# A change to a kernel

A Trainium2 kernel in raw Bass. Each change is traced through the code before it is run; then its result is given, and at the end why.

## The inputs

From the reference program:

~~~python
D_MODEL = 1024
BATCH = 1
SEQ = 1024
DEPTH = 1
HEAD_DIM = 64
N_HEADS = 4
BRANCH_W = N_HEADS * HEAD_DIM
N_BRANCH = 4
Q_BLOCK = 128
CMP_BLOCK = 32
SEL_BLOCK = 64
SEL_TOPK = 16
NSA_WINDOW = 512
SWA_WINDOW = 128
SWA_KV_HEADS = 2
RET_CHUNK = 128
RMS_EPS = 1e-6
LN_EPS = 1e-5
NEG_INF = -1e30
TINY = 1e-30
FORCED_SCORE = 1e4
IN_WIDTHS = (
    BRANCH_W, 6 * HEAD_DIM, 3 * N_HEADS, BRANCH_W,
    BRANCH_W, SWA_KV_HEADS * HEAD_DIM, SWA_KV_HEADS * HEAD_DIM, BRANCH_W,
    BRANCH_W, BRANCH_W, BRANCH_W, BRANCH_W,
    BRANCH_W, BRANCH_W, BRANCH_W, BRANCH_W,
)
IN_W = sum(IN_WIDTHS)
IN_OFFSETS = tuple(int(v) for v in np.cumsum(IN_WIDTHS)[:-1])
D_MIX = D_MODEL
D_CONF = D_MIX // 4
D_ATT = D_MIX // 4
D_SC = D_MIX // 4
D_POOL = D_MIX - D_CONF - D_ATT - D_SC
N_ATT_HEADS = D_ATT // HEAD_DIM
CONF_KERNEL = 31
SC_KERNEL = 3
POOL_WINDOWS = (2, 4, 8, 16)
N_POOL_GROUPS = len(POOL_WINDOWS)
POOL_GROUP_DIM = D_POOL // N_POOL_GROUPS
D_FF = 4 * D_MODEL
def setup_inputs(seed=0):
    out = dict(first_inputs(seed))
    for name, value in second_inputs(seed + 1).items():
        if name != "x":
            out[name + "_2"] = value
    return out
def setup_inputs(seed=0):
    import zlib
    import numpy as np
    out = dict(_drawn_inputs(seed))
    spreads = {}
    factors = {'b_ada': 3.53,
     'norm_g': 3.641,
     'cmp_pos': 8.0,
     'sink': 200.0,
     'b_forget_2': 8.0,
     'conf_ln_g_2': 3.643,
     'conf_ln_b_2': 21.35,
     'pool_scale_2': 2.775,
     'g_ple_pre_2': 5.764}
    for name, (base, spread) in spreads.items():
        noise = np.random.default_rng([zlib.crc32(name.encode()), seed]).standard_normal(out[name].shape)
        drawn = base * np.exp(spread * noise) if base else spread * noise
        out[name] = jnp.asarray(drawn.astype(out[name].dtype))
    for name, factor in factors.items():
        out[name] = (out[name] * factor).astype(out[name].dtype)
    return out
~~~

## The kernel

This version passes the check below. Parts that the changes do not touch are left out, as marked.

~~~python
from contextlib import ExitStack
import numpy as np
import concourse.bass as bass
from concourse import mybir
ALU = mybir.AluOpType
ACT = mybir.ActivationFunctionType
F32 = mybir.dt.float32
F32R = mybir.dt.float32r
BF16 = mybir.dt.bfloat16
I32 = mybir.dt.int32
AX = mybir.AxisListType.X
P = 128
S = 1024
D = 1024
NC = D // P
NB = S // P
H = 4
DH = 64
BW = H * DH
HALF = 512
FF = 4 * D
NCMP = S // 32
TINY = 1e-30
NEG = -1e30
SLOPES = [2.0 ** (-8.0 * (h + 1) / H) for h in range(H)]
# ... lines 26 to 32 left out
NGATE = 3 * H
# ... lines 34 to 65 left out
BLOCK_OFF = [P * int(v) for v in np.cumsum([0] + BLOCK_LEN)]
PARTS = {"F": 8, "M": 10, "D": 8}
def dense_part_events(names):
    return [("dense", INDEX[n], part) for n in names for part in range(PARTS[BLOCKS[INDEX[n]][0]])]
def last_part(ev):
    return ev[2] == PARTS[BLOCKS[ev[1]][0]] - 1
def weight(ev):
    if ev[0] == "soft":
        u, first, n = ev[1:]
# ... lines 75 to 81 stand in the diff
    out, done, passed = [], 0, 0.0
    for n, ev in enumerate(dense):
        out.append(ev)
        while done < len(steps) and passed + weight(steps[done]) / 2 <= (n + 1) * total / len(dense):
            passed += weight(steps[done])
            out.append(steps[done])
            done += 1
    return out + steps[done:]
def unit(u):
    ph, r = ("SWA", "SEL", "WIN", "FGT")[u // 32], u % 32
    if ph == "FGT":
        h, i = r // NB, r % NB
    else:
        h, i = 2 * (r // 16) + r % 2, r % 16 // 2
    lo = {"SWA": max(0, i - 1), "SEL": 0, "WIN": max(0, i - 4), "FGT": 0}[ph]
    return ph, h, i, lo, i + 1 - lo
KTILE = [{"SWA": unit(u)[1] // 2, "SEL": 0, "WIN": 1, "FGT": unit(u)[1] // 2}[unit(u)[0]] for u in range(128)]
KSPLITS = [u for u in range(128) if u == 0 or (unit(u)[0], KTILE[u]) != (unit(u - 1)[0], KTILE[u - 1])]
QKEY = [(unit(u)[0], unit(u)[1] // 2, unit(u)[2]) for u in range(128)]
QFIRST = [u for u in range(128) if u == 0 or QKEY[u] != QKEY[u - 1]]
QLAST = [u - 1 for u in QFIRST[1:]] + [127]
# ... lines 103 to 108 stand in the diff
STICK = [(h, half, j) for h in range(H) for half in range(2) for j in range(4 * half + 3, -1, -1)]
STICK_DIAG = [j * P >= half * HALF for _, half, j in STICK]
DIAG_COUNT = [int(v) for v in np.cumsum(STICK_DIAG)]
def stick_q0(s):
    _, half, j = STICK[s]
    return max(0, j * P - half * HALF)
def soft_events(first, n):
    out = []
    for u in range(first, first + n + 3):
        if u < first + n and u in KSPLITS:
            out.append(("ksplit", u))
        out.append(("soft", u, first, n))
# ... lines 121 to 127 left out
def list_timeline():
# ... lines 129 to 131 left out
        ev = dense_part_events([br + "z0", br + "z1"])
# ... lines 133 to 137 left out
    ret = [("ret", n) for n in range(NB + 1)] + [("retnorm",)]
# ... lines 139 to 146 left out
    tl += spread(dense_part_events(merge_names("C")),
                 [ev for s in range(5) for ev in (("cmp", s), ("pause",), ("pause",))]
# ... lines 149 to 175 left out
    for ev in TIMELINE:
# ... lines 177 to 195 left out
def table_layout():
    at, out = 0, {}
    for name, n in [("dist", S), ("ident", P), ("strict", P), ("tri", P), ("negones", P), ("ones", P),
                    ("up", P), ("low", P), ("cdist", NB * NCMP), ("cmask", NB * NCMP), ("gc", 2),
# ... lines 200 to 215 left out
def build(nc, xT, pT, wstream, wada, vecs, tables, rtables, cw1, cw2, wpw, wpool, out):
    with ExitStack() as ctx:
# ... lines 218 to 223 left out
        def sem(name):
            return ctx.enter_context(nc.semaphore(name))
# ... lines 226 to 238 left out
        rst = at("rst", 125, [P, NB, 2, DH])
        cb = at("cb", 121, [P, S])
        ct = at("ct", 125, [P, S])
        cu = at("cu", 129, [P, 2, S])
        ytok = at("ytok", 137, [P, NB, BW])
# ... lines 244 to 246 left out
        sq8 = at("sq8", 145, [P, NB, BW])
        sring = [sbuf[0], sbuf[1], pbuf[0]]
# ... lines 249 to 256 left out
        brv = at("brv", 177, [P, 2, NB, P])
        dq = at("dq", 64, [P, 2, S])
        dk = at("dk", 72, [P, 2, S])
        dv = at("dv", 80, [P, 2, NB, P])
        dt_ = at("dt", 88, [P, 2, NB, P])
# ... lines 262 to 281 left out
        def small(name, shape, dt=F32):
            n = int(np.prod(shape[1:])) * (2 if dt == BF16 else 4)
            t = at(name, small_at[0], shape, dt)
            small_at[0] += (n + 31) // 32 * 32 / 1024
            return t
        vec = small("vec", [P, NVEC])
        identb = small("identb", [P, P], BF16)
        upb = small("upb", [P, P], BF16)
        lowb = small("lowb", [P, P], BF16)
        csil = small("csil", [P, 8])
        mod = small("mod", [P, 24])
        gmul = small("gmul", [P, 8])
        nsink = small("nsink", [P, 4])
        fgp = small("fgp", [P, 8])
        nmx = small("nmx", [P, 4])
# ... lines 297 to 302 stand in the diff
        kct = small("kct", [P, NCMP])
        vc4 = small("vc4", [P, DH])
        hsil = small("hsil", [DH, 5 * NCMP])
        assert base + small_at[0] * 1024 <= 229344, small_at[0]
        cw2s = at("cw2s", 185, [DH, CMP_W2])
        wpws = at("wpws", 186, [P, 2, BW])
        wpls = at("wpls", 188, [P, 2, P])
        def t_(name, a=0, n=None):
            o, w = TABLES[name]
            return tab[:, o + a:o + (w if n is None else a + n)]
# ... lines 313 to 316 left out
        ps4 = psum("ps4", [P, S])
        ps6 = psum("ps6", [P, HALF])
        ps7 = psum("ps7", [P, HALF])
        psb = [ps4[:, 0:HALF], ps4[:, HALF:S]]
        skz = [psb[0], psb[1], ps6]
        res_dram = nc.dram_tensor("res_dram", [P, NC, S], F32, kind="Internal").ap()
        small_in, x_in, raw_in, rtab_in = (sem(n) for n in ("small_in", "x_in", "raw_in", "rtab_in"))
        ada_in = [[sem("ada_in%d%d" % (i, half)) for half in range(2)] for i in range(3)]
        cmp_in, xres_in, res_out, res_in, p_in, pw_in, out_done = (
            sem(n) for n in ("cmp_in", "xres_in", "res_out", "res_in", "p_in", "pw_in", "out_done"))
        x_lo2, pq_done, pq_used, tq_done, tq_added, n2_t, res_odd, turned = (
            sem(n) for n in ("x_lo2", "pq_done", "pq_used", "tq_done", "tq_added", "n2_t", "res_odd", "turned"))
        w_hi, w_lo, tile_done = sem("w_hi"), sem("w_lo"), sem("tile_done")
        slot_free = [sem("slot_free0"), sem("slot_free1")]
        x_hi, x_lo, x_src = sem("x_hi"), sem("x_lo"), sem("x_src")
        y_src, y_hi, y_lo = sem("y_src"), sem("y_hi"), sem("y_lo")
        u_src, u_hi, u_lo = sem("u_src"), sem("u_hi"), sem("u_lo")
        prod_done, sum_done = sem("prod_done"), sem("sum_done")
        csil_done, mod_mm, mod_done, masks_done = sem("csil_done"), sem("mod_mm"), sem("mod_done"), sem("masks_done")
        chunk_ready, sq_done, sq_added, nsum, nstd, nrstd = (
            sem(n) for n in ("chunk_ready", "sq_done", "sq_added", "nsum", "nstd", "nrstd"))
        dve_chain, act_chain, pool_chain = sem("dve_chain"), sem("act_chain"), sem("pool_chain")
        s_scores, s_biased, s_negmax, s_exp, s_pt, s_ptsb, s_out, s_norm, s_esk = (
            sem(n) for n in ("s_scores", "s_biased", "s_negmax", "s_exp", "s_pt", "s_ptsb", "s_out", "s_norm", "s_esk"))
        r_s, r_st, r_qx, r_state, r_o, r_y, r_sq, r_var, ret_done = (
            sem(n) for n in ("r_s", "r_st", "r_qx", "r_state", "r_o", "r_y", "r_sq", "r_var", "ret_done"))
        k_z, k_abs, k_log, k_sp, k_sum, k_r, k_a, k_mask, k_o, k_y = (
            sem(n) for n in ("k_z", "k_abs", "k_log", "k_sp", "k_sum", "k_r", "k_a", "k_mask", "k_o", "k_y"))
        c_pos, c_h, c_hs, c_kv, c_kvs, c_s, c_sb, c_e, c_p, c_t, c_tb, c_o, c_y = (
            sem("c_%s" % n) for n in ("pos", "h", "hs", "kv", "kvs", "s", "sb", "e", "p", "t", "tb", "o", "y"))
        f_x, f_abs, f_log, f_c, f_ct, f_ci, f_bc, f_cb = (
            sem("f_%s" % n) for n in ("x", "abs", "log", "c", "ct", "ci", "bc", "cb"))
        conf_done, m_mean, m_cent, m_sq, m_var, m_std, m_hat, m_silu, m_pw, m_pool, m_pool_in, sc_done, pl_in, pl_done = (
# ... lines 350 to 357 stand in the diff
        def wait_evacuated(eng, name, extra=0):
            g = TILE[name] + extra
            eng.wait_ge(slot_free[g % 2], g // 2 + 1)
        def wait_tile(eng, g):
            eng.wait_ge(tile_done, g + 1)
        def wait_split(eng, v, k):
# ... lines 364 to 383 left out
        def query_ids(u, first, count):
            ids = [QID[v] for v in ((u, u + 1) if u == first else (u + 1,)) if v < first + count and v in QFIRST]
            return ids
        def q_parts(m):
            ring = qpf if QKEY[QFIRST[m]][0] == "FGT" else qp
# ... lines 389 to 446 left out
        def _(pe):
            mm_ = nc.tensor.matmul
            order = [0]
            def ordered(ins):
                order[0] += 1
                ins.then_inc(pe_order, 1)
# ... lines 453 to 456 left out
            def three(outs, k_w, k_x, b, hi, lo, first, last):
                for j, (w, x) in enumerate(((whi, hi), (whi, lo), (wlo, hi))):
                    for half in range(2):
                        o = mm_(outs[:, half * HALF:(half + 1) * HALF], w[b % 2][:, k_w, :],
                                x[:, k_x, half * HALF:(half + 1) * HALF],
                                start=first and j == 0, stop=last and j == 2)
# ... lines 463 to 506 left out
            def turn(name):
# ... lines 508 to 512 left out
                for tb in range(NB):
                    o = nc.tensor.transpose(slot[g % 2][:, tb * rows:(tb + 1) * rows], z[0:rows, tb * P:(tb + 1) * P],
                                            t_("ident")[0:rows, 0:rows])
                o.then_inc(tile_done, 1)
            def ytrans(g, n):
                wait_slot(g)
                for tb in range(NB):
                    o = nc.tensor.transpose(slot[g % 2][:, tb * P:(tb + 1) * P], ytok[:, tb, n * P:(n + 1) * P],
                                            t_("ident"))
                o.then_inc(tile_done, 1)
            def column_sum(k, acc, added, n):
                pe.wait_ge(added, n)
                pe.wait_ge(nstd, k)
                for half in range(2):
                    o = mm_(psb[half], t_("ones"), acc[:, half * HALF:(half + 1) * HALF], start=True, stop=True)
                o.then_inc(nsum, 1)
            def chunk_sums(k, j):
                if k:
                    pe.wait_ge(nstd, k)
                for n in range(NC):
                    pe.wait_ge(pq_done, 8 * j + n + 1)
                    for half in range(2):
                        o = mm_(psb[half], t_("ones"), sbuf[n % 2][:, half * HALF:(half + 1) * HALF],
# ... lines 536 to 539 left out
            def retention(n):
                if n < NB:
# ... lines 542 to 554 left out
                    if n >= 1:
                        pe.wait_ge(r_state, min(n, NB - 1))
                    if n < NB - 1:
# ... lines 558 to 582 left out
            def transposes(m, bi):
                nb = unit(m)[4]
                done = BATCH_END[m] - batches(m) + bi
                if done >= 1:
                    pe.wait_ge(s_ptsb, done)
                for c in range(4 * bi, min(nb, 4 * bi + 4)):
                    o = nc.tensor.transpose(ps6[:, (c - 4 * bi) * P:(c - 4 * bi + 1) * P],
                                            sring[m % 3][:, c * P:(c + 1) * P], t_("ident"))
                o.then_inc(s_pt, 1)
            def soft(u, first, count):
                m = u - 3
                if first <= m < first + count:
                    ph, h, i, lo, nb = unit(m)
                    pe.wait_ge(s_ptsb, BATCH_END[m])
# ... lines 597 to 600 left out
                    for c in range(nb):
                        if ph == "SWA":
                            v = brv[:, 0, lo + c, DH * (h // 2):DH * (h // 2) + DH]
# ... lines 604 to 610 left out
                    o.then_inc(s_out, 1)
                m = u - 2
                if first <= m < first + count:
                    pe.wait_ge(s_exp, m + 1)
                    transposes(m, 0)
                if u < first + count:
                    ph, h, i, lo, nb = unit(u)
# ... lines 618 to 627 left out
                    if u >= 1:
                        pe.wait_ge(s_biased, u)
                    r0 = DH * (h % 2)
                    pe.wait_ge(kl_done, sum(k <= u for k in KSPLITS))
                    pe.wait_ge(ql_done, QID[u] + 1)
# ... lines 633 to 646 left out
                    o.then_inc(s_scores, 1)
# ... lines 648 to 650 left out
            def stick(s):
# ... lines 652 to 665 left out
                if 2 <= s < NSTICK + 2:
# ... lines 667 to 669 left out
                    first = j == 4 * half + 3
# ... lines 671 to 752 left out
            def modulation(t):
                pe.wait_ge(ada_acc, {1: 1, 0: 2, 2: 3}[t])
# ... lines 755 to 761 left out
            for ev in TIMELINE:
# ... lines 763 to 782 left out
                elif ev[0] == "soft":
                    if ev[2] == U_FGT and ev[1] < U_FGT + NFGT and unit(ev[1])[2] == 0:
# ... lines 785 to 788 left out
                        pe.wait_ge(s_biased, ev[1])
# ... lines 790 to 793 left out
                        pe.wait_ge(f_cb, h + 1)
# ... lines 795 to 848 left out
        def _(act):
# ... lines 850 to 870 left out
            def std(k):
                act.wait_ge(nsum, k + 1)
                if k:
                    act.wait_ge(napplied, k)
                nc.scalar.activation(pbuf[1][:], ps4[:], ACT.Sqrt, bias=t_("eps6"), scale=1.0 / D).then_inc(nstd, 1)
            def evacuate(b):
# ... lines 877 to 888 left out
                elif name[0] in "DBCAE" and name[1] in "vtg":
# ... lines 890 to 898 left out
                    elif br == "C":
                        act.wait_ge(s_scores, NSWA)
# ... lines 901 to 910 left out
                elif name[0] in "DBCA" and name[1] == "z":
# ... lines 912 to 917 left out
                    else:
                        act.wait_ge(s_scores, U_FGT)
# ... lines 920 to 938 left out
                elif name == "Ef":
# ... lines 940 to 943 left out
                    nc.scalar.activation(cb[0:4, :], cb[0:4, :], ACT.Exp, scale=-1.0).then_inc(act_chain, 1)
                    act.wait_ge(act_chain, NSTICK + 1)
                    nc.scalar.activation(cb[0:4, :], cb[0:4, :], ACT.Ln, bias=1.0).then_inc(f_log, 1)
# ... lines 947 to 996 left out
            def soft(u, first, count):
                m = u - 2
                if first <= m < first + count:
                    nb = unit(m)[4]
                    if m >= 1:
                        act.wait_ge(s_out, m)
                    for bi in range(batches(m)):
                        act.wait_ge(s_pt, BATCH_END[m] - batches(m) + bi + 1)
# ... lines 1005 to 1007 left out
                if u < first + count:
                    ph, h, i, lo, nb = unit(u)
                    act.wait_ge(s_negmax, u + 1)
                    if ph == "SWA":
                        nc.scalar.activation(esk[:, u % 4:u % 4 + 1], v_("sink", h, 1), ACT.Exp,
                                             bias=nmx[:, u % 4:u % 4 + 1]).then_inc(s_esk, 1)
                    w = nb * P
                    nc.scalar.activation(sring[u % 3][:, 0:w], sring[u % 3][:, 0:w], ACT.Exp,
                                         bias=nmx[:, u % 4:u % 4 + 1],
                                         accum_out=den[:, u % 4:u % 4 + 1]).then_inc(s_exp, 1)
# ... lines 1018 to 1038 left out
            for ev in TIMELINE:
# ... lines 1040 to 1055 left out
                elif ev[0] == "soft":
                    if ev[2] == U_FGT and ev[1] < U_FGT + NFGT and unit(ev[1])[2] == 0:
                        h = unit(ev[1])[1]
                        act.wait_ge(f_bc, h + 1)
                        nc.scalar.activation(cb[:], ps4[:], ACT.Copy).then_inc(f_cb, 1)
                    for m in query_ids(*ev[1:]):
                        ph, t, i = QKEY[QFIRST[m]]
                        wait_evacuated(act, {"SWA": "B", "FGT": "E"}.get(ph, "A") + "q%d" % t)
                        if m >= 2:
                            act.wait_ge(s_scores, QLAST[m - 2] + 1)
                        nc.scalar.activation(q_parts(m)[0], brq[:, t, i * P:(i + 1) * P], ACT.Copy
                                             ).then_inc(qh_done, 1)
                    soft(ev[1], ev[2], ev[3])
                elif ev[0] == "ksplit":
                    u = ev[1]
                    ph, t = unit(u)[0], KTILE[u]
                    wait_evacuated(act, {"SWA": "B", "FGT": "E"}.get(ph, "A") + "k%d" % t)
                    if ph == "FGT":
                        act.wait_ge(res_out, 16 * NC)
                    else:
                        act.wait_ge(y_lo, 2 if ph == "SWA" else 6)
                    if u:
                        act.wait_ge(s_scores, u)
                    nc.scalar.activation((khif if ph == "FGT" else khi)[:], brk[:, t, :], ACT.Copy
                                         ).then_inc(kh_done, 1)
# ... lines 1081 to 1100 left out
                elif ev[0] == "fprep":
                    act.wait_ge(f_ct, 1)
                    nc.scalar.activation(flat(ci), ps7[:, 0:4 * NB], ACT.Copy).then_inc(f_ci, 1)
# ... lines 1104 to 1114 left out
                elif ev[0] == "norm2":
                    std(1)
                    act.wait_ge(n2_t, 1)
                    nc.scalar.activation(pbuf[0][:], pbuf[0][:], ACT.Sqrt, bias=t_("eps6"),
# ... lines 1119 to 1145 left out
                elif ev[0] == "mix":
                    wait_tile(act, LAST_USE[3])
                    act.wait_ge(sc_done, 2)
                    for t in range(2):
                        split_wide(4 + t, scy[:, t, :])
                    for t in range(2):
                        act.wait_ge(mix_src, 1 + t)
                        split_wide(2 + t, pbuf[t][:])
                    for t in range(2):
                        act.wait_ge(mix_src, 3 + t)
# ... lines 1156 to 1161 left out
                    nc.scalar.activation(sx[:], ps4[:], ACT.Sqrt, bias=t_("eps6"), scale=1.0 / BW).then_inc(m_std, 1)
# ... lines 1163 to 1166 left out
                    for t in range(2):
                        act.wait_ge(mix_src, 5 + t)
                        split_wide(t, cu[:, t, :])
        @block.gpsimd
        def _(pool):
            tt = nc.gpsimd.tensor_tensor
            def split_weights(b):
                n = BLOCK_LEN[b]
                pool.wait_ge(w_hi, b + 1)
                tt(flat(wlo[b % 2])[:, 0:n], raw[:, 0:n], flat(whi[b % 2])[:, 0:n].bitcast(F32),
                   ALU.subtract).then_inc(w_lo, 1)
            def split_wide(v, pos, k, src):
                if pos % 2:
                    pool.wait_ge(x_hi, 8 * v + pos + 1)
                    tt(xlo[:, k, :], src, xhi[:, k, :].bitcast(F32), ALU.subtract).then_inc(x_lo, 1)
            def add_square(j, n):
                if n:
# ... lines 1184 to 1186 left out
                    tt(pbuf[0][:], pbuf[0][:], sbuf[n % 2][:], ALU.add).then_inc(sq_added, 1)
            def split_narrow(n, src):
                pool.wait_ge(y_hi, n + 1)
                tt(ylo[:, n % 2, :], src, yhi[:, n % 2, :].bitcast(F32), ALU.subtract).then_inc(y_lo, 1)
            def add_residual(k):
                for n in range(1, NC, 2):
# ... lines 1193 to 1195 left out
                    tt(res[:, n, :], res[:, n, :], mm[:, n, :], ALU.add).then_inc(res_odd, 1)
            chain = [0]
            def link(ins):
                chain[0] += 1
                ins.then_inc(pool_chain, 1)
                pool.wait_ge(pool_chain, chain[0])
            def window_sums(t):
# ... lines 1203 to 1210 left out
                for step in range(1 + 2 * t + 1):
                    last = step == 2 * t + 1
                    sh = 1 << step
                    dst = zs[step % 2]
                    link(nc.gpsimd.tensor_copy(dst[:, 0:sh], src[:, 0:sh]))
                    ins = tt(dst[:, sh:S], src[:, sh:S], src[:, 0:S - sh], ALU.add)
                    if last:
                        ins.then_inc(pl_in, 1)
                    else:
                        link(ins)
                    src = dst
            split_weights(0)
            for ev in TIMELINE:
                if ev[0] == "dense":
# ... lines 1225 to 1227 left out
                    if last_part(ev):
                        if name[0] in "BCA" and name[1] == "m":
                            r, n = BRANCHES.index(name[0]), int(name[2])
                            wait_evacuated(pool, name, 1)
                            tt(mm[:, n, :], mm[:, n, :], zs[0][:], ALU.add).then_inc(sum_done, 1)
                        elif name[0] == "o":
                            n = int(name[1])
                            add_square(0, n)
                            if n:
# ... lines 1237 to 1239 left out
                                tt(acc2[:], acc2[:], sqr2[n % 2][:], ALU.add).then_inc(tq_added, 1)
                        elif name[0] == "x":
                            add_square(1, int(name[1]))
                        elif name[0] == "u":
                            e, n = (int(v) for v in name[1:].split("_"))
                            pool.wait_ge(u_hi, UPS * e + n + 1)
                            tt(ulo[:, n, :], tbuf[n % 2][:], uhi[:, n, :].bitcast(F32), ALU.subtract
# ... lines 1247 to 1254 left out
                elif ev[0] == "soft":
                    for m in query_ids(*ev[1:]):
                        _, t, i = QKEY[QFIRST[m]]
                        q_h, q_l = q_parts(m)
                        pool.wait_ge(qh_done, m + 1)
                        tt(q_l, brq[:, t, i * P:(i + 1) * P], q_h.bitcast(F32), ALU.subtract).then_inc(ql_done, 1)
                elif ev[0] == "ret" and 1 <= ev[1] < NB:
                    n = ev[1]
                    if n == 1:
# ... lines 1264 to 1266 left out
                        pool.wait_ge(napplied, 1)
# ... lines 1268 to 1271 left out
                elif ev[0] == "stick":
# ... lines 1273 to 1280 left out
                    if 0 <= m < NSTICK:
# ... lines 1282 to 1295 left out
                        tt(skl[(m + 1) % 2][:, c0:HALF], skl[m % 2][:, c0:HALF], skt[m % 4][:, c0:HALF],
                           ALU.add).then_inc(k_sum, 1)
# ... lines 1298 to 1317 left out
        def _(dve):
            v = nc.vector
            chain = [0]
            def link(ins):
                chain[0] += 1
                ins.then_inc(dve_chain, 1)
                dve.wait_ge(dve_chain, chain[0])
            def rstd(k):
                dve.wait_ge(nstd, k + 1)
                link(v.reciprocal(pbuf[1][:], pbuf[1][:]))
# ... lines 1328 to 1330 left out
            def add_residual(k, j, post):
                rstd(k)
                if j == 0:
                    dve.wait_ge(res_in, 16 * NC)
                for n in range(NC):
                    scaled(mm[:, n, :], mm[:, n, :], v_(post, n, 1), t_ready)
                    if n % 2 == 0:
                        dve.wait_ge(t_ready, 8 * j + n + 1)
                        v.tensor_tensor(res[:, n, :], res[:, n, :], mm[:, n, :], ALU.add).then_inc(res_added, 1)
            def applied(k, s_, n):
# ... lines 1341 to 1347 stand in the diff
                v.tensor_copy(dst, slot[g % 2][:]).then_inc(slot_free[g % 2], 1)
            def evacuate(b):
                kind, name = BLOCKS[b]
                g = TILE[name]
                if name[0] in "DBCA" and name[1] == "m":
                    r, n = BRANCHES.index(name[0]), int(name[2])
                    wait_tile(dve, g + 1)
# ... lines 1355 to 1358 left out
                elif name[0] == "o":
# ... lines 1360 to 1362 left out
                    v.scalar_tensor_tensor(out=mm[:, n, :], in0=slot[g % 2][:], scalar=mod[:, 16 + n:17 + n],
                                           in1=mm[:, n, :], op0=ALU.mult, op1=ALU.add).then_inc(slot_free[g % 2], 1)
                elif name == "Ef":
                    wait_evacuated(dve, "Ef")
                    v.tensor_scalar(cb[0:4, :].bitcast(I32), ct[0:4, :].bitcast(I32), 0x7FFFFFFF, None,
# ... lines 1368 to 1370 left out
                    link(v.scalar_tensor_tensor(out=pbuf[0][0:4, :], in0=ct[0:4, :], scalar=0.0, in1=cb[0:4, :],
                                                op0=ALU.min, op1=ALU.subtract))
                    v.tensor_tensor_scan(ct[0:4, :], pbuf[1][0:4, :], pbuf[0][0:4, :], 0.0, ALU.mult, ALU.add
# ... lines 1374 to 1379 left out
                elif name in ("Esc0", "Esc1"):
# ... lines 1381 to 1383 left out
                    if t:
                        dve.wait_ge(sc_done, 1)
# ... lines 1386 to 1388 left out
                    for k in (1, 0):
                        sh = 2 - k
                        link(v.scalar_tensor_tensor(out=scy[:, t, sh:S], in0=su[:, 0:S - sh],
                                                    scalar=v_("sc", 3 * t + k, 1), in1=scy[:, t, sh:S],
                                                    op0=ALU.mult, op1=ALU.add))
                elif name in ("Esb0", "Esb1"):
                    t = int(name[3])
                    wait_tile(dve, g)
# ... lines 1397 to 1403 stand in the diff
                    dve.wait_ge(pl_in, t + 1)
                    for r0, z in ((0, zs[0]), (DH, zs[1])):
                        rr = slice(r0, r0 + DH)
                        link(v.scalar_tensor_tensor(out=ply[rr, t, 16:S], in0=z[rr, 16:S],
                                                    scalar=t_("invw", t, 1)[rr, :], in1=vv[rr, 16:S],
                                                    op0=ALU.mult, op1=ALU.subtract))
                        link(v.tensor_tensor(ply[rr, t, 0:16], z[rr, 0:16], t_("invc", 16 * t, 16)[rr, :], ALU.mult))
                        ins = v.tensor_tensor(ply[rr, t, 0:16], ply[rr, t, 0:16], vv[rr, 0:16], ALU.subtract)
                        if r0:
                            ins.then_inc(pl_done, 1)
                        else:
                            link(ins)
# ... lines 1416 to 1424 left out
                elif name[0] == "d":
                    e, m = (int(w) for w in name[1:].split("_"))
                    for t in range(2):
                        n, gg = 2 * m + t, g + t
                        if e:
# ... lines 1430 to 1432 left out
                            v.tensor_tensor(mm[:, n, :], slot[gg % 2][:], mm[:, n, :], ALU.add
# ... lines 1434 to 1442 left out
            def turn(name):
                g, t = TILE["turned " + name], int(name[2])
                wait_tile(dve, g)
                if name[1] == "v":
                    dst = (dv if name[0] == "D" else brv)[:, t, :, :].rearrange("p b n -> p (b n)")
                    ins = v.tensor_copy(dst, slot[g % 2][:])
                elif name[1] == "t":
                    dve.wait_ge(rtab_in, 16)
                    ins = v.tensor_tensor(dt_[:, t, :, :], slot[g % 2][:].rearrange("p (b n) -> p b n", b=NB),
                                          zt[:, t, :].unsqueeze(1).to_broadcast([P, NB, P]), ALU.mult)
                else:
                    ins = v.tensor_copy(flat(gates), slot[g % 2][:, 0:NB * NGATE])
                ins.then_inc(slot_free[g % 2], 1)
            def split_wide(v_, pos, k, src):
                if pos % 2 == 0:
# ... lines 1458 to 1504 stand in the diff
                    dve.wait_ge(k_z, s + 1)
                    if s >= 4:
                        dve.wait_ge(k_r, s - 3)
                        dve.wait_ge(k_sum, s - 3)
                    v.tensor_scalar(skt[s % 4][:, c0:HALF].bitcast(I32), skz[s % 3][:, c0:HALF].bitcast(I32),
                                    0x7FFFFFFF, None, ALU.bitwise_and).then_inc(k_abs, 1)
                if 1 <= s <= NSTICK:
# ... lines 1512 to 1515 left out
                    ins = v.scalar_tensor_tensor(out=t[:, c0:HALF], in0=skz[m % 3][:, c0:HALF], scalar=0.0,
                                                 in1=t[:, c0:HALF], op0=ALU.max, op1=ALU.add)
                    if STICK_DIAG[m]:
                        link(ins)
                        ins = v.tensor_tensor(t[:, c0:c0 + P], t[:, c0:c0 + P], t_("strict"), ALU.mult)
                    ins.then_inc(k_sp, 1)
                if s >= 3 and STICK[s - 3][1:] == (1, 0):
# ... lines 1523 to 1526 left out
                    v.tensor_copy(ytok[:, :, h * DH:(h + 1) * DH],
                                  ps7[:].rearrange("p (b d) -> p b d", b=NB)).then_inc(k_y, 1)
            def retention(n):
                if n < NB:
# ... lines 1531 to 1536 left out
                    if n < NB - 1:
                        for t in range(2):
                            u = ps6[:, t * DH:(t + 1) * DH]
                            if n == 0:
                                ins = v.tensor_copy(rst[:, 1, t, :], u)
                            else:
                                if t == 0:
                                    dve.wait_ge(r_state, n)
                                ins = v.scalar_tensor_tensor(out=rst[:, n + 1, t, :], in0=rst[:, n, t, :],
                                                             scalar=t_("gc", t, 1), in1=u,
                                                             op0=ALU.mult, op1=ALU.add)
                            if t == 0:
                                link(ins)
                            else:
                                ins.then_inc(r_state, 1)
# ... lines 1552 to 1555 left out
            def retention_norm():
# ... lines 1557 to 1560 left out
                dve.wait_ge(r_y, NB)
                link(v.tensor_reduce(st32[:, 0, :], y, AX, ALU.add))
                link(v.tensor_scalar(st32[:, 0, :], st32[:, 0, :], -1.0 / DH, None, ALU.mult))
                link(v.tensor_tensor(y, y, wide_(st32[:, 0, :]), ALU.add))
                link(v.tensor_tensor(sq, y, y, ALU.mult))
                v.tensor_reduce(st32[:, 1, :], sq, AX, ALU.add).then_inc(r_var, 1)
                dve.wait_ge(r_sq, 1)
                link(v.reciprocal(st32[:, 3, :], st32[:, 2, :]))
                v.tensor_tensor(y, y, wide_(st32[:, 3, :]), ALU.mult).then_inc(ret_done, 1)
            def compress(s):
                if s == 0:
                    wait_evacuated(dve, "Acmp")
                    z = acmp[:].rearrange("p (c l) -> p c l", l=32)
                    v.tensor_tensor(z, z, v_("pos").unsqueeze(1).to_broadcast([P, NCMP, 32]), ALU.add
                                    ).then_inc(c_pos, 1)
                elif s == 2:
# ... lines 1577 to 1580 left out
                    w = NB * NCMP
                    for h in range(H):
                        link(v.scalar_tensor_tensor(out=sbuf[0][:, h * w:(h + 1) * w], in0=t_("cdist"),
                                                    scalar=SLOPES[h], in1=ps4[:, h * w:(h + 1) * w],
                                                    op0=ALU.mult, op1=ALU.add))
                    link(v.tensor_reduce(st32[:, 0, :], s3, AX, ALU.max, negate=True))
                    v.tensor_tensor(s3, s3, wide_(st32[:, 0, :]), ALU.add).then_inc(c_sb, 1)
                    dve.wait_ge(c_e, 1)
                    s4 = sbuf[0][:].rearrange("p (h w) -> p h w", h=H)
                    link(v.tensor_tensor(s4, s4, t_("cmask").unsqueeze(1).to_broadcast([P, H, w]), ALU.mult))
                    link(v.tensor_reduce(st32[:, 1, :], s3, AX, ALU.add))
                    link(v.tensor_scalar(st32[:, 1, :], st32[:, 1, :], TINY, None, ALU.max))
                    link(v.reciprocal(st32[:, 2, :], st32[:, 1, :]))
                    v.tensor_tensor(s3, s3, wide_(st32[:, 2, :]), ALU.mult).then_inc(c_p, 1)
                elif s == 4:
                    wait_evacuated(dve, "turned Ag1")
                    wait_tile(dve, TILE["yC1"])
                    for h in range(H):
                        dve.wait_ge(c_o, h + 1)
                        v.tensor_tensor(ytok[:, :, h * DH:(h + 1) * DH], ps7[:].rearrange("p (b d) -> p b d", b=NB),
                                        gates[:, :, 3 * h:3 * h + 1].to_broadcast([P, NB, DH]), ALU.mult
                                        ).then_inc(c_y, 1)
            dve.wait_ge(small_in, 32)
# ... lines 1604 to 1610 stand in the diff
                    for cols, src, loaded in parts:
                        dve.wait_ge(ada_in[t][loaded], 16)
                        dst = ada_sum[t][:, cols]
                        if kc == 0:
                            ins = v.tensor_scalar(dst, src, csil[:, 0:1], None, ALU.mult)
                        else:
                            ins = v.scalar_tensor_tensor(out=dst, in0=src, scalar=csil[:, kc:kc + 1], in1=dst,
                                                         op0=ALU.mult, op1=ALU.add)
                        if kc == 7 and (cols.stop == D):
                            ins.then_inc(ada_acc, 1)
                        else:
                            link(ins)
# ... lines 1623 to 1627 left out
            link(v.tensor_tensor(mod[:, 0:16], ps6[:, 0:16], v_("b_ada", 0, 16), ALU.add))
            link(v.tensor_scalar(gmul[:], mod[:, 8:16], 1.0, None, ALU.add))
            v.tensor_tensor(gmul[:], gmul[:], v_("norm_g"), ALU.mult).then_inc(mod_done, 1)
            for ev in TIMELINE:
# ... lines 1632 to 1642 left out
                elif ev[0] == "gate_mod":
# ... lines 1644 to 1646 left out
                    v.tensor_tensor(mod[:, 16:24], ps6[:, 16:24], v_("b_ada", 16, 8), ALU.add).then_inc(mod_done, 1)
# ... lines 1648 to 1651 left out
                elif ev[0] == "ksplit":
                    u = ev[1]
                    dve.wait_ge(kh_done, KSPLITS.index(u) + 1)
                    v.tensor_tensor(brkl[:, KTILE[u], :], brk[:, KTILE[u], :],
                                    (khif if u >= U_FGT else khi)[:].bitcast(F32), ALU.subtract
                                    ).then_inc(kl_done, 1)
# ... lines 1658 to 1663 left out
                elif ev[0] == "conv":
# ... lines 1665 to 1670 left out
                    if k < 30:
                        ins = v.scalar_tensor_tensor(out=cacc[:, t, sh:S], in0=cu[:, t, 0:S - sh], scalar=w,
                                                     in1=cacc[:, t, sh:S], op0=ALU.mult, op1=ALU.add)
                        if k < 29:
                            link(ins)
                        else:
                            ins.then_inc(conf_done, 1)
                elif ev[0] == "norm1":
                    rstd(0)
                    dve.wait_ge(mod_done, 1)
                    for n in range(NC + 1):
                        if n < NC:
                            link(v.scalar_tensor_tensor(out=mm[:, n, :], in0=mm[:, n, :], scalar=gmul[:, n:n + 1],
                                                        in1=pbuf[1][:], op0=ALU.mult, op1=ALU.mult))
                            v.tensor_scalar(mm[:, n, :], mm[:, n, :], mod[:, n:n + 1], None, ALU.add
# ... lines 1686 to 1692 left out
                elif ev[0] == "norm2":
                    rstd(1)
                    dve.wait_ge(nsum, 3)
                    link(v.tensor_tensor(pbuf[0][:], ps4[:], pbuf[1][:], ALU.mult))
                    v.tensor_tensor(pbuf[0][:], pbuf[0][:], pbuf[1][:], ALU.mult).then_inc(n2_t, 1)
                    dve.wait_ge(nstd, 3)
                    link(v.reciprocal(pbuf[0][:], pbuf[0][:]))
# ... lines 1700 to 1724 left out
                elif ev[0] == "norm5":
                    add_residual(7, 2, "g_ple_post")
                elif ev[0] == "mix":
                    split_wide(3, 0, 4, scy[:, 0, :])
                    dve.wait_ge(s_norm, 128)
                    for t in range(2):
                        g = TILE["yE%d" % t]
# ... lines 1732 to 1745 stand in the diff
                        v.scalar_tensor_tensor(out=cacc[:, t, :], in0=ps4[:], scalar=-1.0 / BW, in1=cacc[:, t, :],
                                               op0=ALU.mult, op1=ALU.add).then_inc(m_cent, 1)
                    dve.wait_ge(m_std, 1)
                    link(v.reciprocal(sx[:], sx[:]))
                    for t in range(2):
                        v.tensor_tensor(cacc[:, t, :], cacc[:, t, :], sx[:], ALU.mult).then_inc(m_hat, 1)
                    for t in range(2):
# ... lines 1753 to 1759 stand in the diff
    p = np.arange(P)[:, None]
    def put(name, value):
        o, w = TABLES[name]
        t[:, o:o + w] = value
    j = np.arange(S)[None, :]
    rel = j - p - (S - P)
    put("dist", np.where(rel <= 0, rel, -1e32))
# ... lines 1767 to 1774 left out
    i = np.arange(NB * NCMP)[None, :]
    dist = (i // NCMP) * P + p - 32 * (i % NCMP) - 31
    put("cdist", np.where(dist >= 0, -dist, -1e32))
    put("cmask", dist >= 0)
# ... lines 1779 to 1816 left out
        elif name in ("Bk0", "Bk1"):
# ... lines 1818 to 1827 left out
        elif name[0] in "ox":
# ... lines 1829 to 1900 left out
~~~

## The check

Each version is built for the chip and then run in the instruction-level simulator with its race detector on. The run must end, and the outputs must be finite and agree with the reference within bounds. A version can fail by a data race, a semaphore race, a deadlock, NaN or inf, wrong values, a read of memory that it has not written, or a refusal by the build. The simulator fills memory that was never written with NaN and refuses most reads of bytes that still belong to an earlier tile.

## Change 1, to the kernel above

~~~diff
--- before.py
+++ after.py
@@ -75,7 +75,7 @@
         return 1.5 + sum(0.5 * unit(v)[4] for v in (u, u - 2) if first <= v < first + n)
     if ev[0] == "stick" and ev[1] < NSTICK:
         return 1.0 + (HALF - stick_q0(ev[1])) / P
-    return 2.0
+    return 5.0 if ev[0] == "pause" else 2.0
 NTAPS_EARLY = 40
 def spread(dense, steps):
     total = sum(weight(ev) for ev in steps)
@@ -103,6 +103,8 @@
 QID = [int(np.searchsorted(QFIRST, u, side="right")) - 1 for u in range(128)]
 def batches(u):
     return -(-unit(u)[4] // 4)
+FAC_STEPS = [2 if unit(u)[0] == "FGT" else 3 for u in range(128)]
+FAC_END = [int(v) for v in np.cumsum(FAC_STEPS)]
 BATCH_END = [int(v) for v in np.cumsum([batches(u) for u in range(128)])]
 NRET, NSTICK, NSWA, NSEL, NWIN, NFGT = NB, H * 12, 32, 32, 32, 32
 U_SWA, U_SEL, U_WIN, U_FGT = 0, 32, 64, 96
@@ -297,6 +299,7 @@
         den = small("den", [P, 4])
         esk = small("esk", [P, 4])
         fac = small("fac", [P, 4])
+        token = small("token", [P, 2])
         gates = small("gates", [P, NB, 12])
         st32 = small("st32", [P, 4, 32])
         ci = small("ci", [P, NB, 4])
@@ -350,8 +353,8 @@
             sem(n) for n in ("conf_done", "m_mean", "m_cent", "m_sq", "m_var", "m_std", "m_hat", "m_silu", "m_pw",
                              "m_pool", "m_pool_in", "sc_done", "pl_in", "pl_done"))
         pe_order = sem("pe_order")
-        kh_done, kl_done, qh_done, ql_done, ada_acc = (
-            sem(n) for n in ("kh_done", "kl_done", "qh_done", "ql_done", "ada_acc"))
+        kh_done, kl_done, qh_done, ql_done, ada_acc, s_fac = (
+            sem(n) for n in ("kh_done", "kl_done", "qh_done", "ql_done", "ada_acc", "s_fac"))
         res_added, t_ready, napplied, mix_src, m_pw_in = (
             sem(n) for n in ("res_added", "t_ready", "napplied", "mix_src", "m_pw_in"))
         nblocks = len(BLOCKS)
@@ -1341,7 +1344,7 @@
                 dve.wait_ge(s_, n)
                 if k:
                     dve.wait_ge(napplied, k)
-                v.tensor_copy(fac[:, 0:1], fac[:, 1:2]).then_inc(napplied, 1)
+                v.tensor_copy(token[:, 0:1], token[:, 1:2]).then_inc(napplied, 1)
             def copy_out(name, dst, extra=0):
                 g = TILE[name] + extra
                 wait_tile(dve, g)
@@ -1397,7 +1400,7 @@
                     v.tensor_tensor(scy[:, t, :], slot[g % 2][:], scy[:, t, :], ALU.mult
                                     ).then_inc(slot_free[g % 2], 1)
                     wait_evacuated(dve, name)
-                    v.tensor_copy(fac[:, 0:1], fac[:, 1:2]).then_inc(sc_done, 1)
+                    v.tensor_copy(token[:, 0:1], token[:, 1:2]).then_inc(sc_done, 1)
                 elif name in ("Ep0", "Ep1"):
                     t = int(name[2])
                     vv = (sx, su)[t]
@@ -1458,47 +1461,64 @@
                     dve.wait_ge(x_hi, 8 * v_ + pos + 1)
                     v.tensor_tensor(xlo[:, k, :], src, xhi[:, k, :].bitcast(F32), ALU.subtract).then_inc(x_lo2, 1)
             def soft(u, first, count):
-                if u < first + count:
-                    ph, h, i, lo, nb = unit(u)
-                    w = nb * P
-                    dve.wait_ge(s_scores, u + 1)
-                    if u >= 3:
-                        dve.wait_ge(s_pt, BATCH_END[u - 3])
-                    if ph == "FGT":
-                        dve.wait_ge(f_cb, h + 1)
-                        v.scalar_tensor_tensor(out=sring[u % 3][:, 0:w], in0=ps4[:, 0:w], scalar=ci[:, i, h:h + 1],
-                                               in1=cb[:, 0:w], op0=ALU.add, op1=ALU.subtract).then_inc(s_biased, 1)
-                    else:
-                        o = (NB - 1 - i + lo) * P
-                        v.scalar_tensor_tensor(out=sring[u % 3][:, 0:w], in0=t_("dist", o, w), scalar=SLOPES[h],
-                                               in1=ps4[:, 0:w], op0=ALU.mult, op1=ALU.add).then_inc(s_biased, 1)
-                    dve.wait_ge(s_biased, u + 1)
-                    nm = nmx[:, u % 4:u % 4 + 1]
-                    ins = v.tensor_reduce(nm, sring[u % 3][:, 0:w], AX, ALU.max, negate=True)
-                    if ph == "SWA":
-                        link(ins)
-                        ins = v.tensor_tensor(nm, nm, nsink[:, h:h + 1], ALU.min)
-                    ins.then_inc(s_negmax, 1)
                 m = u - 3
                 if first <= m < first + count:
                     ph, h, i, lo, nb = unit(m)
-                    dve.wait_ge(s_out, m + 1)
-                    d, f = den[:, m % 4:m % 4 + 1], fac[:, m % 4:m % 4 + 1]
-                    if ph == "SWA":
-                        link(v.tensor_tensor(d, d, esk[:, m % 4:m % 4 + 1], ALU.add))
-                    link(v.tensor_scalar(d, d, TINY, None, ALU.max))
-                    link(v.reciprocal(f, d))
+                    f = fac[:, m % 4:m % 4 + 1]
                     y = ytok[:, i, h * DH:(h + 1) * DH]
                     o = ps7[:, 0:DH]
+                    dve.wait_ge(s_out, m + 1)
+                    dve.wait_ge(s_fac, FAC_END[m])
                     if ph in ("SEL", "WIN"):
-                        gi = 3 * h + (1 if ph == "SEL" else 2)
-                        link(v.tensor_tensor(f, f, gates[:, i, gi:gi + 1], ALU.mult))
                         v.scalar_tensor_tensor(out=y, in0=o, scalar=f, in1=y, op0=ALU.mult, op1=ALU.add
                                                ).then_inc(s_norm, 1)
                     else:
                         if m == first:
                             wait_tile(dve, TILE["yD1" if ph == "SWA" else "yA1"])
                         v.tensor_scalar(y, o, f, None, ALU.mult).then_inc(s_norm, 1)
+                m = u - 2
+                nsteps = FAC_STEPS[m] if first <= m < first + count else 0
+                def factor(step):
+                    ph, h, i, lo, nb = unit(m)
+                    d, f = den[:, m % 4:m % 4 + 1], fac[:, m % 4:m % 4 + 1]
+                    if step == 0:
+                        dve.wait_ge(s_exp, m + 1)
+                    else:
+                        dve.wait_ge(s_fac, FAC_END[m] - nsteps + step)
+                    if ph == "SWA" and step == 0:
+                        v.tensor_tensor(d, d, esk[:, m % 4:m % 4 + 1], ALU.add).then_inc(s_fac, 1)
+                    elif step == (1 if ph == "SWA" else 0):
+                        v.tensor_scalar(d, d, TINY, None, ALU.max).then_inc(s_fac, 1)
+                    elif step == (2 if ph == "SWA" else 1):
+                        v.reciprocal(f, d).then_inc(s_fac, 1)
+                    else:
+                        gi = 3 * h + (1 if ph == "SEL" else 2)
+                        v.tensor_tensor(f, f, gates[:, i, gi:gi + 1], ALU.mult).then_inc(s_fac, 1)
+                if u < first + count:
+                    uph, uh, ui, ulo_, unb = unit(u)
+                    w = unb * P
+                    dve.wait_ge(s_scores, u + 1)
+                    if u >= 3:
+                        dve.wait_ge(s_pt, BATCH_END[u - 3])
+                    if uph == "FGT":
+                        dve.wait_ge(f_cb, uh + 1)
+                        v.scalar_tensor_tensor(out=sring[u % 3][:, 0:w], in0=ps4[:, 0:w], scalar=ci[:, ui, uh:uh + 1],
+                                               in1=cb[:, 0:w], op0=ALU.add, op1=ALU.subtract).then_inc(s_biased, 1)
+                    else:
+                        o = (NB - 1 - ui + ulo_) * P
+                        v.scalar_tensor_tensor(out=sring[u % 3][:, 0:w], in0=t_("dist", o, w), scalar=SLOPES[uh],
+                                               in1=ps4[:, 0:w], op0=ALU.mult, op1=ALU.add).then_inc(s_biased, 1)
+                    if nsteps:
+                        factor(0)
+                    dve.wait_ge(s_biased, u + 1)
+                    nm = nmx[:, u % 4:u % 4 + 1]
+                    ins = v.tensor_reduce(nm, sring[u % 3][:, 0:w], AX, ALU.max, negate=True)
+                    if uph == "SWA":
+                        link(ins)
+                        ins = v.tensor_tensor(nm, nm, nsink[:, uh:uh + 1], ALU.min)
+                    ins.then_inc(s_negmax, 1)
+                for step in range(1 if u < first + count else 0, nsteps):
+                    factor(step)
             def stick(s):
                 if s < NSTICK:
                     c0 = stick_q0(s)
@@ -1604,7 +1624,7 @@
             link(v.tensor_copy(identb[:], t_("ident")))
             link(v.tensor_copy(upb[:], t_("up")))
             link(v.tensor_copy(lowb[:], t_("low")))
-            link(v.memset(fac[:], 1.0))
+            link(v.memset(token[:], 1.0))
             v.tensor_scalar(nsink[:], v_("sink"), -1.0, None, ALU.mult).then_inc(masks_done, 1)
             def ada_products(t, tiles):
                 for kc, parts in enumerate(tiles):
@@ -1732,14 +1752,14 @@
                         wait_tile(dve, g)
                         v.tensor_copy(pbuf[t][:], slot[g % 2][:]).then_inc(slot_free[g % 2], 1)
                         wait_evacuated(dve, "yE%d" % t)
-                        v.tensor_copy(fac[:, 0:1], fac[:, 1:2]).then_inc(mix_src, 1)
+                        v.tensor_copy(token[:, 0:1], token[:, 1:2]).then_inc(mix_src, 1)
                     split_wide(3, 2, 2, pbuf[0][:])
                     for t in range(2):
                         dve.wait_ge(m_pool, t + 1)
                         v.tensor_scalar(ply[:, t, :], ps4[:], v_("pool_scale", t, 1), None, ALU.mult
                                         ).then_inc(m_pool_in, 1)
                         dve.wait_ge(m_pool_in, t + 1)
-                        v.tensor_copy(fac[:, 0:1], fac[:, 1:2]).then_inc(mix_src, 1)
+                        v.tensor_copy(token[:, 0:1], token[:, 1:2]).then_inc(mix_src, 1)
                     split_wide(3, 4, 6, ply[:, 0, :])
                     dve.wait_ge(m_mean, 1)
                     for t in range(2):
@@ -1753,7 +1773,7 @@
                         dve.wait_ge(m_pw, t + 1)
                         v.tensor_copy(cu[:, t, :], ps4[:]).then_inc(m_pw_in, 1)
                         dve.wait_ge(m_pw_in, t + 1)
-                        v.tensor_copy(fac[:, 0:1], fac[:, 1:2]).then_inc(mix_src, 1)
+                        v.tensor_copy(token[:, 0:1], token[:, 1:2]).then_inc(mix_src, 1)
                     split_wide(3, 6, 0, cu[:, 0, :])
 def tables():
     t = np.zeros((P, NTABLE), np.float32)
~~~

### Trace

1. The hunks in order.
   - `weight`: a `pause` event weighs 5.0 instead of 2.0. This touches only the interleaving in `spread`.
   - `FAC_STEPS` and `FAC_END`: count tables for units 0..127.
   - `token`: a new [P, 2] F32 SBUF buffer.
   - `s_fac`: a new semaphore.
   - `applied`, the `sc_done` copy and the three `mix_src` copies: `fac` becomes `token`.
   - `soft` on the Vector engine: normalisation of u-3 moves ahead of the bias of u. The factor work (`den`, `esk`, `fac`, `gates`) moves from u-3 to u-2 and uses `s_fac` instead of `dve_chain`.
   - The opening memset initialises `token`, no longer `fac`.

2. Pause weight. The printed spread has five `cmp` and ten `pause` events. The old total of these events is 30. The new total of these events is 60. Does a shifted `cmp 4` reach `wait_tile(dve, TILE["yC1"])` before TensorE can make that tile? The contents of `merge_names` and the rest of the call are left out, so the exact position of `yC1` is not visible. All engines walk the same `TIMELINE`, so a uniform shift keeps them consistent.

3. Step counts. SWA runs add, max, reciprocal: 3. SEL and WIN run max, reciprocal, gate multiply: 3. FGT runs max, reciprocal: 2. `FAC_STEPS` gives 3, 3, 3, 2. `FAC_END[0]`=3, `FAC_END[95]`=288, `FAC_END[96]`=290, `FAC_END[127]`=352. In `factor`, the SWA branches match steps 0, 1, 2. The others match max at 0, reciprocal at 1 and gate at 2, and FGT never reaches the `else`.

4. First trips, first=0.
   - u=0 and u=1: m is negative, so `nsteps` is 0 and no negative index is read.
   - u=2: m=0. Bias 2 is issued, `factor(0)` waits `s_exp` >= 1 and raises `s_fac` to 1. The negmax pair follows, then step 1 waits 3-3+1=1 and step 2 waits 2, ending at 3.
   - u=3: normalisation of 0 waits `s_out` >= 1 and `s_fac` >= 3, then `factor(0)` of unit 1 raises to 4.
   
   Middle, u=99 in FGT, if the segment starts at 96: normalisation of 96 waits 290. Unit 97 then goes to 292, with step 1 waiting 292-2+1=291.
   
   Last: u=129 has m=127 and runs both steps from `range(0, 2)`, because `u < first + count` is false. At u=130, m=128 fails the range test before `FAC_STEPS[m]` is evaluated, and normalisation of 127 waits 352.

5. Can different increments meet an `s_fac` wait? All increments come from the Vector engine. Each step above 0 waits for the step before. Step 0 of unit u-2 has no such wait, but normalisation of u-3 has already waited for `FAC_END[u-3]` in the same call. At a segment's start, the previous segment's final call did that. The counts cannot be met out of turn.

6. Does the Python closure read the wrong unit? `factor` reads the enclosing `m` and `nsteps`, both last assigned for u-2, and unpacks `ph, h, i` locally. The bias code uses `uph, uh, ui, ulo_, unb`, so the names do not cross. `o` is reassigned only after normalisation has used the ps7 view.

7. `den` and `esk`. The producer of `den[m%4]` is ScalarE's Exp with `accum_out`, which increments `s_exp`. The new `dve.wait_ge(s_exp, m + 1)` covers it directly. `esk` is written by the activation issued just before that Exp, with its own `s_esk`. The Trainium skill's page on PSUM states that the ScalarE queue is strict FIFO. The former route through `s_out` started from that same Exp increment and had no printed `s_esk` wait either. Does ScalarE overwrite these columns too early? Reuse is by unit m+4, whose activations wait `s_negmax` >= m+5. That increment comes in Vector event m+4, after event m+3 waited `FAC_END[m]`. All reads of `den` and `esk` precede it.

8. `fac`. Column m%4 is written in event m+2 by the reciprocal, perhaps rewritten by the gate multiply, and read in event m+3 behind `dve.wait_ge(s_fac, FAC_END[m])`. The Trainium skill on VectorE warns that program order alone can leave a same-engine read-after-write of a [P,1] scalar stale. Every such pair here has a semaphore wait. The earlier reader of the column is normalisation of m-4, in event m-1, three events before the rewrite. `fac` is no longer memset, but each used column gets its reciprocal first, and every printed placeholder copy now uses `token`. Whether a left-out line still copies `fac[:, 1:2]` cannot be seen.

9. `token`. The memset covers both columns and is linked in the preamble ahead of the TIMELINE copies. The copies read column 1 and write column 0, so they cannot disturb a live factor. The buffer takes 32 padded bytes under the 229344 assertion; `base` and `NVEC` are left out, so that total cannot be formed. One semaphore is added and the printed list stays near 130.

10. Does the new order close a cycle? Vector event u first waits for output u-3. TensorE event u makes that output before transposing u-2 and before scores u. It needs `s_ptsb` for u-3, which ScalarE supplies in event u-1 before its Exp of u-1. The transposes of u-3 need Exp u-3, which rests on Vector event u-3. Of the biases, TensorE scores u-1 needed only bias u-2. No link passes through bias u, so the moved wait is satisfiable. `factor(0)` waits for Exp u-2, resting on negmax of u-2, two events back. That closes too.

11. The moved `wait_tile` for `yD1` or `yA1`. It now stands before bias first+3 instead of after it. If that tile were issued on TensorE only after scores first+4, which wait for bias first+3, a cycle would appear. The timeline lines that place these transposes are left out. Nothing printed places them that late, so no fault is established.

12. PSUM and ring. `sring[u%3]` is still rewritten only after `s_pt` >= `BATCH_END[u-3]`. `ps4` is still released by `s_biased`. The normalisation reads bank `ps7` after `s_out`. Issuing `factor(0)` between bias and reduction touches only `den` and `esk`, and the reduction still waits `s_biased` >= u+1. For FGT head changes TensorE waits `s_biased` >= u, which needs only event u-1.

13. Weighing. No certain fault is found. The riskiest new access is the early update of `den` at u-2, closed by `dve.wait_ge(s_exp, m + 1)` on the producing side and by the `FAC_END` wait ahead of `s_negmax` on the reuse side. The remaining doubt is ordered as follows: a deadlock from the moved tile wait or the shifted `cmp` events, then an unseen `fac` reader, then the space assertion. The forecast is a pass.

Verdict before the run: it passes the check (chance of passing: 84 in 100).

### Result

The version passed the check.

## Why change 1 passed

A near version failed with a data race:

~~~text
RaceCondition: Single-core race (core 0)
READ(fac_129) without proper synchronization with prior op WRITE(fac_129) which is DVE instruction #1129, but this READ is only synchronized with DVE instructions through #1128.
Prior Instruction I-20129 : DVE TensorCopy wait:S[slot_free0]>=70 out=[dt.float32@fac_129_set:[[4, 128], [1, 1]]] in=[dt.float32@fac_129_set+1:[[4, 128], [1, 1]]]  update:S[sc_done]++1
[cut]
~~~

From that version to this one (the hunks that bear on the fault; 4 others are left out):

~~~diff
--- before.py
+++ after.py
@@ -300,4 +300,5 @@
         esk = small("esk", [P, 4])
         fac = small("fac", [P, 4])
+        token = small("token", [P, 2])
         gates = small("gates", [P, NB, 12])
         st32 = small("st32", [P, 4, 32])
@@ -1400,5 +1401,5 @@
                                     ).then_inc(slot_free[g % 2], 1)
                     wait_evacuated(dve, name)
-                    v.tensor_copy(fac[:, 0:1], fac[:, 1:2]).then_inc(sc_done, 1)
+                    v.tensor_copy(token[:, 0:1], token[:, 1:2]).then_inc(sc_done, 1)
                 elif name in ("Ep0", "Ep1"):
                     t = int(name[2])
@@ -1624,5 +1625,5 @@
             link(v.tensor_copy(upb[:], t_("up")))
             link(v.tensor_copy(lowb[:], t_("low")))
-            link(v.memset(fac[:], 1.0))
+            link(v.memset(token[:], 1.0))
             v.tensor_scalar(nsink[:], v_("sink"), -1.0, None, ALU.mult).then_inc(masks_done, 1)
             def ada_products(t, tiles):
~~~

The easiest place to break is the new lifetime of the factor. `v.reciprocal(f, d)` now writes `fac[:, m % 4]` in event m+2, while the normalisation reads it in event m+3. Dense work can be issued between the two events, including placeholder copies whose only purpose is an increment.

In the passing version those copies touch only `token`, so `dve.wait_ge(s_fac, FAC_END[m])` covers the last writer of the column.

The near version kept `v.tensor_copy(fac[:, 0:1], fac[:, 1:2]).then_inc(sc_done, 1)`. Its message names that copy as the write, DVE instruction #1129, with `update:S[sc_done]++1`, and says that the read is synchronized only through #1128. The reader is cut off. It is likely a normalisation with m % 4 equal to 0, whose `s_fac` wait was already met before the copy. Ordering the copy would not have helped, since it puts column 1 over a live factor in column 0 (values not run).

In the kernel before the change, the reciprocal and its reader stood in one `soft` call, joined by `link`, so no placeholder copy could fall between them.

The deciding rule is that, where VectorE reads what VectorE wrote, a wait or an explicit drain must cover the latest writer of the bytes. The message enforces it, and the Trainium skill on VectorE says that a same-engine [P,1] scalar written by one DVE op and read by the next without a semaphore is read stale.

The trace in hindsight. The forecast was right. Steps 8 and 9 decided it: every printed placeholder copy uses `token`, and those copies "cannot disturb a live factor".

Recounting gives `FAC_END` 288, 290 and 352, and 129 printed semaphores, as the trace had them.

Steps 2 and 11 rested on left-out timeline lines, step 8 on possible unseen `fac` readers, and step 9 on an unseen `base`. The pass settles these for the simulator: no deadlock, no racing `fac` reader and no failed space assertion. Step 7 leaned on ScalarE queue order for `esk`; the pass shows no race there but does not settle the chip.

To carry over. When a change makes a scratch value live across separately scheduled calls, look for every other writer of that buffer, including dummy copies made only to raise a semaphore, and check that the reader's wait covers the last of them.
